# Hybrid block: paged attention, SSD state-space scan and two gated FFNs

A Trainium2 kernel in Tile, and a series of changes to it. Each change is traced through the code, then its result is given.

The kernel carries 576 token columns (512 prompt, 64 sample) through a first FFN, a mixer of attention and a chunked state-space scan, and a second FFN. Products with the weight matrices run on TensorE as three matmuls of high and low parts in `mm3`, with PSUM banks drained by VectorE and ScalarE. Attention runs per head pair and per sample, and closures in `beside` compute gate tiles into `thD` and `zD` between samples. The scan works through four groups; each chunk uses the running log decay both as rows of `cumD` and as transposed columns in `TT`. Tagged pool slots and tracked reads and writes order the engines, and DRAM tiles carry intermediate values between phases.

## The inputs

The reference program's inputs, by name, type and shape:

~~~text
x_prompt: float32 [1, 512, 1024]
x_sample: float32 [8, 8, 1024]
cache_k: float32 [1, 160, 128, 4, 64]
cache_v: float32 [1, 160, 128, 4, 64]
cache_logf: float32 [1, 160, 128, 16]
state_ssm: float32 [1, 8, 32, 64, 128]
state_conv: float32 [1, 8, 3, 3072]
page_table: int32 [8, 16]
ffn1_norm: float32 [1, 1024]
ffn1_w_gate: float32 [1, 1024, 2816]
ffn1_w_up: float32 [1, 1024, 2816]
ffn1_w_down: float32 [1, 2816, 1024]
mix_norm: float32 [1, 1024]
w_in: float32 [1, 1024, 8752]
conv_w: float32 [1, 4, 3072]
conv_b: float32 [1, 3072]
dt_bias: float32 [1, 32]
a_log: float32 [1, 32]
d_skip: float32 [1, 32]
ssd_norm: float32 [1, 2048]
q_norm: float32 [1, 64]
k_norm: float32 [1, 64]
b_f: float32 [1, 16]
w_ssd_proj: float32 [1, 2048, 1024]
w_attn_proj: float32 [1, 1024, 1024]
w_out: float32 [1, 1024, 1024]
ffn2_norm: float32 [1, 1024]
ffn2_w_gate: float32 [1, 1024, 2816]
ffn2_w_up: float32 [1, 1024, 2816]
ffn2_w_down: float32 [1, 2816, 1024]
~~~

## The kernel

This version passes the check below. Parts that the changes do not touch are left out, as marked.

~~~python
from contextlib import ExitStack
import numpy as np
import concourse.bass as bass
import concourse.tile as tile
from concourse import mybir
F32 = mybir.dt.float32
F32R = mybir.dt.float32r
I32 = mybir.dt.int32
AF = mybir.ActivationFunctionType
ALU = mybir.AluOpType
AX = mybir.AxisListType
PSUM = bass.MemoryType.PSUM
DRAM = bass.MemoryType.DRAM
P = 128
OFFSET = 3000
D = 1024
NP = 512
NS = 64
NT = NP + NS
HT = NT // 2
B = 8
T = 8
DFF = 2816
NF = DFF // P
DSSM = 2048
CONV = 3072
NPG = 16
NPOOL = 160
EPS = 1e-6
BIG = 1e30
CZ, CX, CB, CC, CDT = 0, 2048, 4096, 4608, 5120
CQ, CK, CV, CF, CGS, CGA = 5152, 6176, 6432, 6688, 6704, 7728
_o = 0
COFF = {}
# ... lines 35 to 38 left out
NCONST = _o
def constants():
    c = np.zeros((P, NCONST), np.float32)
    def put(n, a):
        o, w = COFF[n]
        c[: a.shape[0], o:o + w] = a
# ... lines 45 to 61 left out
    put("scan", np.concatenate([np.tile(row_a, (32, 1)), np.tile(row_c, (16, 1))]) * 1.0)
# ... lines 63 to 68 left out
def ap3(ap, offset, dims):
    return bass.AP(tensor=ap.tensor, offset=ap.offset + offset, ap=[list(d) for d in dims])
def build(ctx, tc, A, O):
    nc = tc.nc
    uid = [0]
    def tl(pool, shape, dt=F32, tag=None, bufs=None):
        uid[0] += 1
        kw = {} if bufs is None else {"bufs": bufs}
        return pool.tile(shape, dt, tag=tag, name=f"{tag}_{uid[0]}", **kw)
    def pool(name, bufs=1, **kw):
        return tc.tile_pool(name=name, bufs=bufs, **kw)
    mm = nc.tensor.matmul
    act = nc.scalar.activation
    V = nc.vector
    G = nc.gpsimd
# ... lines 84 to 94 left out
    def C(n, rows=P):
        o, w = COFF[n]
        return cst[:rows, o - P:o - P + w]
    def bank(tag, bufs=None):
        return tl(sp, [P, 512], tag=tag, bufs=bufs)
    def tr():
        return bank("tr", 2)
    def sm():
        return bank("mm", 2)
    def pv():
        return bank("pv", 2)
    wide = [True, 0]
    def acc():
        wide[1] += 1
        if wide[0] and wide[1] % 2:
            return pv()[:, :HT]
        return tl(accp, [P, 512], tag="acc")[:, :HT]
    def soon():
        return tc.high_priority(offset=OFFSET)
    def hs(half):
        return slice(half * HT, (half + 1) * HT)
    def stage(src, k0, nk, c0, ncol, q=nc.sync):
        st = tl(wp, [P, nk, ncol], tag="stage", bufs=4)
        q.dma_start(out=st, in_=src[k0 * P:(k0 + nk) * P, c0:c0 + ncol].rearrange("(k p) c -> p k c", p=P))
        return st
    turn = [0]
    share = [0]
    def split(view, nk, m=P):
        hi = tl(wp, [P, nk, m], F32R, tag="whi", bufs=4)
        lo = tl(wp, [P, nk, m], F32R, tag="wlo", bufs=4)
        turn[0] += 1
        e = G if share[0] and turn[0] % share[0] == 0 else V
        with soon():
            act(hi, view, AF.Copy)
            e.tensor_tensor(lo, view, hi.bitcast(F32), ALU.subtract)
        return hi, lo
    class Cols:
        def __init__(self, src, c0, k0=0, nk=8, width=256):
            self.src, self.c0, self.k0, self.nk, self.width = src, c0, k0, nk, width
            self.at = None
        def load(self, j, queues=(nc.sync, nc.sync, nc.sync)):
            per = self.width // P
            if self.at != j // per:
                self.at = j // per
                self.st = []
                for k in range(0, self.nk, 4):
                    n = min(4, self.nk - k)
                    self.st.append((n, stage(self.src, self.k0 + k, n, self.c0 + self.at * self.width, self.width, queues[k // 4])))
            return self
        def get(self, j):
            per = self.width // P
            self.load(j)
            o = (j % per) * P
            w = []
            for n, st in self.st:
                hi, lo = split(st[:, :, o:o + P], n)
                w += [(hi[:, i, :], lo[:, i, :]) for i in range(n)]
            return w
    def mm3(out, w, xs, half, first=True, last=True):
        n = len(w)
        for i, ((hi, lo), (xh, xl)) in enumerate(zip(w, xs)):
            a, b = xh[:, hs(half)], xl[:, hs(half)]
            mm(out, lhsT=hi, rhs=a, start=first and i == 0, stop=False)
            mm(out, lhsT=hi, rhs=b, start=False, stop=False)
            mm(out, lhsT=lo, rhs=a, start=False, stop=last and i == n - 1)
    def hilo(hp, view, tagh, tagl, scale=None, n=NT, bufs=None):
        hi = tl(hp, [P, n], F32R, tag=tagh, bufs=bufs)
        lo = tl(hp, [P, n], F32R, tag=tagl, bufs=bufs)
        if scale is None:
            act(hi, view, AF.Copy)
            V.tensor_tensor(lo, view, hi.bitcast(F32), ALU.subtract)
        else:
            act(hi, view, AF.Copy, scale=scale)
            V.scalar_tensor_tensor(lo, view, scale, hi.bitcast(F32), ALU.mult, ALU.subtract)
        return hi, lo
# ... lines 170 to 182 left out
    def spread(y, base, r):
        t = tr()
        for c in range(4):
            mm(t[:, c * P:(c + 1) * P], lhsT=y[:, c:c + 1].to_broadcast([P, P]), rhs=ident, start=True, stop=True)
        act(r[:, :NP], t, AF.Copy)
        t = sm()
        if base:
            mm(t[:, :NS], lhsT=y[:, 4:5].to_broadcast([P, P]), rhs=ident[:, NS:], start=True, stop=True)
        else:
            mm(t[:, :NS], lhsT=y[:NS, 4:5].to_broadcast([NS, P]), rhs=ident[:NS, :NS], start=True, stop=True)
        act(r[:, NP:], t[:, :NS], AF.Copy)
        return r
    def rowscale(s, inv, r):
        with soon():
            t = tr()
            mm(t, lhsT=C("one"), rhs=s[:, :NP], start=True, stop=True)
            t2 = sm()
            mm(t2[:, :NS], lhsT=C("one"), rhs=s[:, NP:], start=True, stop=True)
            V.transpose(r[:, :NP], t)
            V.transpose(r[:, NP:], t2[:, :NS])
            x = tl(tp, [P, NT // 32], tag="rsx", bufs=1)
            V.tensor_scalar(x, r.rearrange("p (b t) -> p b t", t=32)[:, :, 0], inv, EPS, ALU.mult, ALU.add)
            y = rsqrt(x, NT // 32)
            V.transpose(r, y.unsqueeze(2).to_broadcast([P, NT // 32, 32]))
            return r
    class Norm:
        def __init__(self, wcol, sqp=None, xsp=xp):
            self.wcol, self.xs, self.n, self.sqp, self.xsp = wcol, [], 0, sqp, xsp
        def add(self, h, squares=True):
            k = self.n
            self.xs.append(hilo(self.xsp, h, "xh", "xl", scale=P1[:, self.wcol + k:self.wcol + k + 1]))
            self.n += 1
            if not squares:
                return
            if k == 0:
                self.s = tl(self.sqp, [P, NT], tag="ssq", bufs=1)
                act(self.s, h, AF.Square)
            else:
                q = tl(tp, [P, NT], tag="sq", bufs=1)
                act(q, h, AF.Square)
                G.tensor_tensor(self.s, self.s, q, ALU.add)
        def finish(self):
            self.r = rowscale(self.s, 1.0 / D, tl(tp, [P, NT], tag="rbc", bufs=1))
    def silu_half(out, hv, rp):
        n = hv.shape[-1]
        for o0 in range(0, n, HT):
            th = tl(rp, [P, HT], tag="th", bufs=2)
            act(th, hv[:, o0:o0 + HT], AF.Tanh)
            V.scalar_tensor_tensor(out[:, o0:o0 + HT], th, 1.0, hv[:, o0:o0 + HT], ALU.add, ALU.mult)
    hD = tl(dram, [P, 8, NT], tag="hD")
    scD = tl(dram, [P, 24, 24], tag="scD")
# ... lines 234 to 236 left out
    decD = tl(dram, [32, B], tag="decD")
    mattD = tl(dram, [P, 8, NT], tag="mattD")
    thD = tl(dram, [P, 16, NT], tag="thD")
    zD = tl(dram, [P, 16, NT], tag="zD")
    def ffn(nrm, cg, wu, wd, hts, done):
        cu = Cols(wu, 0)
        with pool("hid", reuse_waits="tile") as hidp, pool("ffnt", bufs=2, reuse_waits="tile") as fp:
            for lo_f, hi_f in ((0, 12), (12, NF)):
                hid = []
# ... lines 246 to 271 left out
                for j in range(8):
# ... lines 273 to 279 left out
                    if hi_f == NF:
                        done(j)
    with pool("h1", reuse_waits="tile") as hp:
        hts = [tl(hp, [P, NT], tag=f"h{k}") for k in range(8)]
        nrm1 = Norm(0)
        with pool("xin", side="right", reuse_waits="tile") as xi:
            su = xi
            xin = [tl(xi, [P, D], tag=f"xin{c}") for c in range(5)]
# ... lines 288 to 321 left out
            nrm1.r = spread(rsqrt(x0, 5), 0, tl(tp, [P, NT], tag="rbc", bufs=1))
        with pool("setup2", side="right", reuse_waits="tile") as su:
            q = nc.scalar
            r1 = tl(su, [66, P], tag="r1")
            def rows(o, ap, n):
                q.dma_start(out=r1[o:o + n, :], in_=ap.rearrange("o (k p) -> (o k) p", p=P))
# ... lines 328 to 382 left out
            q.dma_start(out=scD, in_=scT)
        with pool("lg", side="right", reuse_waits="tile") as lp:
            pcol = tl(lp, [P, 1], I32, tag="pcol")
            nc.scalar.dma_start(out=pcol, in_=A["page_table"].rearrange("b n -> (b n)").unsqueeze(1))
# ... lines 387 to 410 left out
        def done1(j):
            nrm2.add(hts[j])
            nc.scalar.dma_start(out=hD[:, j, :], in_=hts[j])
# ... lines 414 to 419 left out
    def gate_tile(gc, j, to):
        w = gc.get(j)
        th = tl(mixp, [P, NT], tag="kf", bufs=2)
        for half in range(2):
            a = acc()
            mm3(a, w, xs, half)
            with soon():
                V.scalar_tensor_tensor(th[:, hs(half)], a, 0.5, rbc[:, hs(half)], ALU.mult, ALU.mult)
        act(th, th, AF.Tanh)
        nc.scalar.dma_start(out=thD[:, to, :], in_=th)
    mixes = ExitStack()
    mixp = mixes.enter_context(pool("mix", reuse_waits="tile"))
    dtT, acsT = [], []
    TT = [tl(mixp, [P, 96], tag=f"TT{c}") for c in range(5)]
    with pool("dtf", side="right", reuse_waits="tile") as dp:
# ... lines 435 to 442 left out
        for half in range(2):
            a = pv()
            mm3(a[:48, :HT], w, xs, half)
            with soon():
                V.tensor_tensor(x0[:, hs(half)], a[:48, :HT], rbc[:48, hs(half)], ALU.mult)
        V.tensor_scalar(x0, x0, C("sgn", 48), bb, ALU.mult, ALU.add)
        e = tl(dp, [48, NT], tag="e")
        act(e, x0, AF.Abs)
        act(e, e, AF.Exp, scale=-1.0)
        w1 = tl(dp, [48, NT], tag="w1")
        V.tensor_scalar(w1, e, 1.0, None, ALU.add)
        ln = tl(dp, [48, NT], tag="ln")
        act(ln, w1, AF.Ln)
        d1 = tl(dp, [48, NT], tag="d1")
        V.scalar_tensor_tensor(d1, w1, 1.0, e, ALU.subtract, ALU.subtract, reverse1=True)
        act(w1, ln, AF.Exp, scale=-1.0)
        V.tensor_tensor(d1, d1, w1, ALU.mult)
        V.tensor_tensor(ln, ln, d1, ALU.add)
        T3 = tl(dp, [96, NT], tag="T3")
        G.memset(T3, 0.0)
        V.scalar_tensor_tensor(T3[:48], x0, 0.0, ln, ALU.max, ALU.add)
        val = tl(dp, [48, NT], tag="val")
        V.tensor_scalar(val, T3[:48], al, None, ALU.mult)
        cum = tl(dp, [48, NT], tag="cum")
        scm = tl(dp, [48, NT], tag="scm")
        nc.scalar.dma_start(out=scm, in_=A["consts"][:48, nkeep:nkeep + NT])
        V.tensor_tensor_scan(cum, scm, val, 0.0, ALU.mult, ALU.add)
        nc.scalar.dma_start(out=cumD, in_=cum)
        V.tensor_scalar(T3[32:48], T3[32:48], -1.0, None, ALU.mult)
        V.tensor_copy(T3[64:96], cum[:32])
        for c in range(5):
            n = P if c < 4 else NS
            t = tr()
            nc.tensor.transpose(t[:n, :96], T3[:, c * P:c * P + n], ident[:96, :96])
            V.tensor_copy(TT[c][:n], t[:n, :96])
            nc.scalar.dma_start(out=acsD[c * P:c * P + n], in_=TT[c][:n, 64:96])
            dst = O["logf_p"].rearrange("a b s h -> (a b s) h")[c * P:(c + 1) * P] if c < 4 else O["logf_s"].rearrange("a b s h -> (a b s) h")
            nc.scalar.dma_start(out=dst, in_=TT[c][:n, 32:48])
        dec = tl(dp, [32, B], tag="dec")
        act(dec, cum[:32, NP:].rearrange("h (b t) -> h b t", t=T)[:, :, T - 1], AF.Exp)
        nc.scalar.dma_start(out=decD, in_=dec)
    decp = tl(mixp, [P, 16, B], tag="decp")
    for e in range(2):
        nc.scalar.dma_start(out=decp[e * 64:(e + 1) * 64], in_=ap3(decD, e * B, [(0, 64), (2 * B, 16), (1, B)]))
    qyp = ExitStack()
    yp = qyp.enter_context(pool("qy", reuse_waits="tile"))
    with pool("att", side="right", reuse_waits="tile") as ap:
        def project(w, out):
            for half in range(2):
                a = acc()
                mm3(a, w, xs, half)
                with soon():
                    V.tensor_tensor(out[:, hs(half)], a, rbc[:, hs(half)], ALU.mult)
        hp_, hq_ = pv(), sm()
        nhead = [0]
        def squares(kf):
            j = nhead[0]
            nhead[0] += 1
            sq = tl(tp, [P, NT], tag="sq", bufs=1)
            act(sq, kf, AF.Square)
            w = C("hE")[:, 18 - 2 * j:38 - 2 * j]
            mm(hp_[:20], lhsT=w, rhs=sq[:, :NP], start=j == 0, stop=j == 9)
            mm(hq_[:20, :NS], lhsT=w, rhs=sq[:, NP:], start=j == 0, stop=j == 9)
        def headnorm(kf, j, wcol, out):
            w = P1[:, wcol:wcol + 1]
            sel = tl(ap, [20, 2, 64], tag="bias", bufs=4)
            G.tensor_copy(sel, ident[:20, 2 * j:2 * j + 2].unsqueeze(2).to_broadcast([20, 2, 64]))
            sel = sel.rearrange("k e m -> k (e m)")
            t = tr()
            mm(t, lhsT=sel, rhs=hr[:, :NP], start=True, stop=True)
            V.scalar_tensor_tensor(out[:, :NP], kf[:, :NP], w, t, ALU.mult, ALU.mult)
            t = tr()
            mm(t[:, :NS], lhsT=sel, rhs=hr[:, NP:], start=True, stop=True)
            V.scalar_tensor_tensor(out[:, NP:], kf[:, NP:], w, t[:, :NS], ALU.mult, ALU.mult)
# ... lines 517 to 603 left out
        def prompt_pair(p, g):
            q = qt[p * 4 + g]
            ob = pv()
            cbs = []
            for e in range(2):
                h = (2 * p + e) * 4 + g
                cb = tl(ap, [P, NP], tag="bias", bufs=4)
                nc.sync.dma_start(out=cb, in_=ap3(cumD, (32 + h) * NT, [(0, P), (1, NP)]))
                cbs.append(cb)
            for i in range(3, -1, -1):
                n = (i + 1) * P
                ss = []
                for e in range(2):
                    G.tensor_tensor(cbs[e][:, i * P:n], cbs[e][:, i * P:n], cm, ALU.add)
                    ss.append(sm())
                    mm(ss[e][:, :n], lhsT=q[e * 64:(e + 1) * 64, i * P:(i + 1) * P], rhs=khat[p][e * 64:(e + 1) * 64, :n],
                       start=True, stop=True)
                pts = []
                for e in range(2):
                    lt = tl(ap, [P, 512], tag="L", bufs=4)
                    mn = tl(tp, [P, 1], tag="mn", bufs=4)
                    V.tensor_tensor_reduce(lt[:, :n], cbs[e][:, :n], ss[e][:, :n], 1.0, 3e38, ALU.add, ALU.min, mn)
                    sum_ = tl(tp, [P, 1], tag="sum", bufs=4)
                    act(lt[:, :n], lt[:, :n], AF.Exp, bias=mn, scale=-1.0, accum_out=sum_)
                    V.reciprocal(sum_, sum_)
                    V.tensor_scalar(lt[:, :n], lt[:, :n], sum_, None, ALU.mult)
                    t = sm()
                    for j in range(i + 1):
                        nc.tensor.transpose(t[:, j * P:(j + 1) * P], lt[:, j * P:(j + 1) * P], ident)
                    ptt = tl(ap, [P, 512], tag="PT", bufs=3)
                    V.tensor_copy(ptt[:, :n], t[:, :n])
                    pts.append(ptt)
                for j in range(i + 1):
                    for e in range(2):
                        kv = 2 * p + e
                        mm(ob[e * 64:(e + 1) * 64, i * P:(i + 1) * P], lhsT=vtok[j][:, kv * 64:(kv + 1) * 64],
                           rhs=pts[e][:, j * P:(j + 1) * P], start=j == 0, stop=j == i)
            y = tl(yp, [P, NT], tag="qy", bufs=10)
            act(y[:, :NP], ob, AF.Copy)
            return y
        ksrc = A["cache_k"].rearrange("o n (s u) k d -> (o n s) (u k d)", u=4)
        vsrc = A["cache_v"].rearrange("o n (s u) k d -> (o n s) (u k d)", u=4)
        ys = tl(ap, [P, 2, 4, NS], tag="ys")
        def gather(tag, src, b, q):
            k = tl(ap, [P, 4, 256], tag=tag, bufs=4)
            G.indirect_dma_start(out=k.rearrange("p u c -> p (u c)"), out_offset=None, in_=src,
                                 in_offset=bass.IndirectOffsetOnAxis(ap=pidx[:, b, q:q + 1], axis=0))
            return k
        def sample(b):
            mx = tl(tp, [P, 5], tag="mxs")
            lts = []
            for jq in range(4):
                kk = gather("kk", ksrc, b, jq)
                kT = []
                for p in range(2):
                    kT.append(tl(ap, [P, 512], tag="kT", bufs=3))
                    t = tl(accp, [P, 512], tag="acc") if b >= 5 else tr()
                    for i in range(4):
                        nc.tensor.transpose(t[:, i * P:(i + 1) * P], kk[:, i, p * P:(p + 1) * P], ident)
                    act(kT[p], t, AF.Copy)
                s = tr()
                for kv in range(4):
                    mm(s[kv * 32:(kv + 1) * 32, :], lhsT=qz[:, kv // 2, b, kv % 2].rearrange("d g t -> d (g t)"),
                       rhs=kT[kv // 2], start=True, stop=True)
                pb = tl(ap, [P, 512], tag="pb", bufs=2)
                nc.sync.dma_start(out=pb, in_=ap3(pastD, b * 16 * NPG * P + jq * 512, [(NPG * P, 16), (0, T), (1, 512)]))
                lt = tl(ap, [P, 512], tag="Ls", bufs=8)
                V.tensor_tensor_reduce(lt.rearrange("p (u e) -> p u e", u=4), pb.rearrange("p (e u) -> p u e", u=4),
                                       s.rearrange("p (u e) -> p u e", u=4), 1.0, mx[:, jq - 1:jq] if jq else 3e38,
                                       ALU.add, ALU.min, mx[:, jq:jq + 1])
                lts.append(lt)
            s = tr()
            for kv in range(4):
                mm(s[kv * 32:(kv + 1) * 32, :NS], lhsT=qz[:, kv // 2, b, kv % 2].rearrange("d g t -> d (g t)"),
                   rhs=khs[kv // 2], start=True, stop=True)
            ln_ = tl(ap, [P, NS], tag="Ln", bufs=1)
            V.tensor_tensor_reduce(ln_, newb[:, b, :], s[:, :NS], 1.0, mx[:, 3:4], ALU.add, ALU.min, mx[:, 4:5])
            sums = tl(tp, [P, 5], tag="sums")
            for jq in range(4):
                act(lts[jq], lts[jq], AF.Exp, bias=mx[:, 4:5], scale=-1.0, accum_out=sums[:, jq:jq + 1])
            act(ln_, ln_, AF.Exp, bias=mx[:, 4:5], scale=-1.0, accum_out=sums[:, 4:5])
            rs = tl(tp, [P, 3], tag="rs")
            V.tensor_reduce(rs[:, 0:1], sums, AX.X, ALU.add)
# ... lines 687 to 709 left out
            for e in range(2):
                V.tensor_scalar(oz[:, e, :], ob[:, :64], rs[:, 1 + e:2 + e], None, ALU.mult)
            t = tr()
            nc.tensor.transpose(t[:, :P], oz.rearrange("r e d -> r (e d)"), ident)
            tv = t[:, :P].rearrange("d (p e g t) -> d p e g t", p=2, e=2, g=4)
# ... lines 715 to 717 left out
        def silu_z(j):
            w = zc.get(j)
            zr = tl(mixp, [P, NT], tag="kf", bufs=2)
            for half in range(2):
                a = acc()
                mm3(a, w, xs, half)
                with soon():
                    V.scalar_tensor_tensor(zr[:, hs(half)], a, 0.5, rbc[:, hs(half)], ALU.mult, ALU.mult)
            th = tl(tp, [P, NT], tag="sq", bufs=1)
            act(th, zr, AF.Tanh)
            V.scalar_tensor_tensor(zr, th, 1.0, zr, ALU.add, ALU.mult)
            nc.scalar.dma_start(out=zD[:, j, :], in_=zr)
        ga = Cols(win, CGA)
        beside = [lambda j=j: gate_tile(ga, j, j) for j in range(8)] + [lambda j=j: silu_z(j) for j in range(16)]
        yt = []
        for b in range(B):
            yt.append(prompt_pair(b // 4, b % 4))
            sample(b)
            for _ in range((6,6,6,6,0,0,0,0)[b]):
                beside.pop(0)()
        for p in range(2):
            for g in range(4):
                G.tensor_copy(yt[p * 4 + g][:, NP:], ys[:, p, g, :])
    xzs = ExitStack()
    xz = xzs.enter_context(pool("xz", side="right", reuse_waits="tile"))
    XR = [P, 3 + NP + B * (T + 3)]
    def conv_tile(ct, w, prev, out):
        xr = tl(xz, XR, tag="xr", bufs=2)
        xsamp = xr[:, 3 + NP:]
        G.memset(xr[:, :3], 0.0)
        G.tensor_copy(xsamp[:, :3 * B], prev)
        a = acc()
        mm3(a, w, xs, 0)
        with soon():
            V.tensor_tensor(xr[:, 3:3 + HT], a, rbc[:, hs(0)], ALU.mult)
        full = tl(accp, [P, 512], tag="acc")
        a = full[:, :HT]
        mm3(a, w, xs, 1)
        with soon():
            V.tensor_tensor(xr[:, 3 + HT:3 + NP], a[:, :NP - HT], rbc[:, HT:NP], ALU.mult)
        with soon():
            V.tensor_tensor(xsamp[:, 3 * B:].rearrange("p (t b) -> p b t", b=B), a[:, NP - HT:].rearrange("p (b t) -> p b t", t=T),
                            rbc[:, NP:].rearrange("p (b t) -> p b t", t=T), ALU.mult)
        n = 3 + (T + 3) * B
        with soon():
            t = full[:n, 512 - P:]
            nc.tensor.transpose(t, xr[:, NP:], ident)
            tt = tl(xz, [n, P], tag="tt", bufs=1)
            act(tt, t, AF.Copy)
        nc.scalar.dma_start(out=O["conv_p"][0, 0, :, ct * P:(ct + 1) * P], in_=tt[:3])
        for j in range(3):
            r = 3 + (T + j) * B
            nc.scalar.dma_start(out=O["conv_s"][0, :, j, ct * P:(ct + 1) * P], in_=tt[r:r + B])
        cv = tl(mixp, [P, NT], tag="kf", bufs=2)
        wc = lambda j: P2[:, j * 24 + ct:j * 24 + ct + 1]
        act(cv[:, :NP], xr[:, :NP], AF.Identity, bias=P1[:, 40 + ct:41 + ct], scale=wc(0))
        act(cv[:, NP:], xsamp[:, :NS], AF.Identity, bias=P1[:, 40 + ct:41 + ct], scale=wc(0))
        for j in range(1, 4):
            V.scalar_tensor_tensor(cv[:, :NP], xr[:, j:j + NP], wc(j), cv[:, :NP], ALU.mult, ALU.add)
            V.scalar_tensor_tensor(cv[:, NP:], xsamp[:, j * B:j * B + NS], wc(j), cv[:, NP:], ALU.mult, ALU.add)
        os = out[:, NP:].rearrange("p (b t) -> p t b", t=T)
        cs = cv[:, NP:].rearrange("p (t b) -> p t b", b=B)
        act(out[:, :NP], cv[:, :NP], AF.Tanh)
        act(os, cs, AF.Tanh)
        V.scalar_tensor_tensor(out[:, :NP], out[:, :NP], 1.0, cv[:, :NP], ALU.add, ALU.mult)
        V.scalar_tensor_tensor(os, os, 1.0, cs, ALU.add, ALU.mult)
    def group_in(g):
        scT = tl(xz, [P, 6, 24], tag="scT", bufs=2)
        nc.sync.dma_start(out=scT[:, :4, :], in_=scD[:, 4 * g:4 * g + 4, :])
        nc.sync.dma_start(out=scT[:, 4:, :], in_=ap3(scD, (16 + g) * 24, [scD.ap[0], (4 * 24, 2), (1, 24)]))
        bT = tl(xz, [P, NT], tag="bT", bufs=2)
        conv_tile(16 + g, Cols(win, CB + g * P, width=P).get(0), scT[:, 4, :], bT)
        cT = tl(xz, [P, NT], tag="cT", bufs=2)
        conv_tile(20 + g, Cols(win, CC + g * P, width=P).get(0), scT[:, 5, :], cT)
        xc = Cols(win, CX + g * 512)
        xg = tl(xz, [P, 4, NT], tag="xg", bufs=2)
        for i in range(4):
            conv_tile(4 * g + i, xc.get(i), scT[:, i, :], xg[:, i, :])
        return bT, cT, xg
    nxt = group_in(0)
    with qyp:
        with pool("yhl", reuse_waits="tile") as yhp:
            yhl = [hilo(yhp, y, "yh", "yl", bufs=8) for y in yt]
            wa = A["w_attn_proj"][0]
            for j in range(8):
                th = tl(mixp, [P, NT], tag="kf", bufs=2)
                nc.sync.dma_start(out=th, in_=thD[:, j, :])
                if j % 2 == 0:
                    sts = []
                    for p in range(2):
                        stg = tl(wp, [P, 4, 256], tag="stage", bufs=4)
                        for e in range(2):
                            nc.sync.dma_start(out=stg[e * 64:(e + 1) * 64],
                                              in_=ap3(wa, (p * 512 + e * 256) * D + j * P, [(D, 64), (64 * D, 4), (1, 256)]))
                        sts.append(stg)
                w = []
                for stg in sts:
                    hi, lo = split(stg[:, :, (j % 2) * P:(j % 2 + 1) * P], 4)
                    w += [(hi[:, i, :], lo[:, i, :]) for i in range(4)]
                mt = tl(tp, [P, NT], tag="sq", bufs=1)
                for half in range(2):
                    a = acc()
                    mm3(a, w, yhl, half)
                    with soon():
                        V.scalar_tensor_tensor(mt[:, hs(half)], th[:, hs(half)], 1.0, a, ALU.add, ALU.mult)
                nc.scalar.dma_start(out=mattD[:, j, :], in_=mt)
    sa = mixes.enter_context(pool("ssdacc", reuse_waits="tile"))
    with xzs, pool("ssd", side="right", reuse_waits="tile") as wk:
        accs = [tl(sa, [P, NT], tag=f"accs{j}") for j in range(8)]
        cz = tl(wk, [P, B, 32], tag="cz")
        lastb = tl(wk, [P, 5, 32], tag="h0", bufs=3)
        nc.scalar.dma_start(out=lastb[:, :4, :], in_=ap3(acsD, (P - 1) * 32, [(0, P), (P * 32, 4), (1, 32)]))
        nc.scalar.dma_start(out=lastb[:NS, 4, :], in_=ap3(acsD, (NP + T - 1) * 32, [(T * 32, B), (0, T), (1, 32)]))
        wdec = tl(mixp, [P, 5, 32], tag="wdec")
        for c in range(5):
            n = P if c < 4 else NS
            V.tensor_tensor(wdec[:n, c, :], lastb[:n, c, :], TT[c][:n, 64:96], ALU.subtract)
            act(wdec[:n, c, :], wdec[:n, c, :], AF.Exp)
            V.tensor_tensor(wdec[:n, c, :], wdec[:n, c, :], TT[c][:n, :32], ALU.mult)
        decb = tl(mixp, [P, 4, 32], tag="decb")
        act(decb, lastb[:, :4, :], AF.Exp)
        def group_scan(g, bT, cT, xg):
            G.memset(cz, 0.0)
            for h in range(2):
                G.tensor_copy(cz[:, 4 * h:4 * h + 4, h * T:(h + 1) * T],
                              cT[:, NP + h * 32:NP + (h + 1) * 32].rearrange("p (b t) -> p b t", t=T))
            ysq = tl(sa, [P, NT], tag="ssq", bufs=2)
            yhl = []
            def gate(o0, n):
                zt = tl(xz, [P, 4, P], tag="zt", bufs=1)[:, :, :n]
                nc.sync.dma_start(out=zt, in_=zD[:, 4 * g:4 * g + 4, o0:o0 + n])
                yv = xg[:, :, o0:o0 + n]
                G.tensor_tensor(yv, yv, zt, ALU.mult)
                q = tl(tp, [P, 4, P], tag="sq", bufs=1)[:, :, :n]
                act(q, yv, AF.Square)
                G.tensor_tensor(q[:, :2, :], q[:, :2, :], q[:, 2:, :], ALU.add)
                G.tensor_tensor(ysq[:, o0:o0 + n], q[:, 0, :], q[:, 1, :], ALU.add)
            def halves(half):
                for i in range(4):
                    if half == 0:
                        yhl.append((tl(wk, [P, NT], F32R, tag="ygh", bufs=4), tl(wk, [P, NT], F32R, tag="ygl", bufs=4)))
                    w = P1[:, 24 + 4 * g + i:25 + 4 * g + i]
                    hi, lo = yhl[i][0][:, hs(half)], yhl[i][1][:, hs(half)]
                    act(hi, xg[:, i, hs(half)], AF.Copy, scale=w)
                    V.scalar_tensor_tensor(lo, xg[:, i, hs(half)], w, hi.bitcast(F32), ALU.mult, ALU.subtract)
            def updates(x, bp):
                xh = tl(wk, [NS, 512], F32R, tag="hT", bufs=2)
                act(xh, x, AF.Copy)
                V.tensor_tensor(x, x, xh.bitcast(F32), ALU.subtract)
                bh = tl(wk, [NS, P], F32R, tag="cbm", bufs=3)
                act(bh, bp, AF.Copy)
                bl = tl(wk, [NS, P], tag="cbm", bufs=3)
                V.tensor_tensor(bl, bp, bh.bitcast(F32), ALU.subtract)
                res = []
                for h in range(2):
                    r = slice(32 * h, 32 * (h + 1))
                    xr = tl(wk, [96, 512], tag="h0", bufs=3)
                    br = tl(wk, [96, P], tag="br", bufs=1)
                    for k, (u, v) in enumerate(((xh.bitcast(F32), bh.bitcast(F32)), (xh.bitcast(F32), bl), (x, bh.bitcast(F32)))):
                        nc.sync.dma_start(out=xr[32 * k:32 * (k + 1)], in_=u[r])
                        nc.scalar.dma_start(out=br[32 * k:32 * (k + 1)], in_=v[r])
                    xs_ = tl(wk, [96, 512], F32R, tag="xs", bufs=2)
                    act(xs_, xr, AF.Copy)
                    bs = tl(wk, [96, 4, P], F32R, tag="bs", bufs=2)
                    G.tensor_tensor(bs, br.unsqueeze(1).to_broadcast([96, 4, P]), C("kb", 96).unsqueeze(2).to_broadcast([96, 4, P]), ALU.mult)
                    res.append((xs_, bs))
                return res
            def chunk(c, hst):
                n = P if c < 4 else NS
                o0 = c * P
                s = sm()
                mm(s[:n, :n], lhsT=bT[:, o0:o0 + n], rhs=cT[:, o0:o0 + n], start=True, stop=True)
                cbm = tl(wk, [P, P], tag="cbm", bufs=3)
                V.tensor_tensor(cbm[:n, :n], s[:n, :n], C("mT") if c < 4 else C("smT", NS), ALU.mult)
                abs_, dks = [], []
                for r0 in (0, 4):
                    ab = tl(wk, [P, 4, P], tag="ab", bufs=3)
                    abv = ab[:n, :, :n]
                    nc.sync.dma_start(out=abv, in_=ap3(cumD, (g * 8 + r0) * NT + o0, [(0, n), (NT, 4), (1, n)]))
                    dk = tl(wk, [P, 4, P], tag="dk", bufs=3)
                    dv = dk[:n, :, :n]
                    for r in range(4):
                        a0 = 64 + g * 8 + r0 + r
                        V.tensor_scalar(dv[:, r, :], abv[:, r, :], TT[c][:n, a0:a0 + 1], 0.0, ALU.subtract, ALU.min)
                    act(dv, dv, AF.Exp)
                    V.tensor_tensor(dv, dv, cbm[:n, :n].unsqueeze(1).to_broadcast([n, 4, n]), ALU.mult)
                    if 0 < c < 4:
                        act(ab, ab, AF.Exp)
                        G.tensor_tensor(ab, ab, cT[:, o0:o0 + P].unsqueeze(1).to_broadcast([P, 4, P]), ALU.mult)
                    abs_.append(ab)
                    dks.append(dk)
                t = sm()
                for i in range(4):
                    nc.tensor.transpose(t[:n, i * P:(i + 1) * P], xg[:, i, o0:o0 + n], ident)
                xdt = tl(wk, [P, 8, 64], tag="xdt", bufs=2)
                tv = t[:n].rearrange("s (r p) -> s r p", p=64)
                V.tensor_tensor(xdt[:n], tv, TT[c][:n, g * 8:(g + 1) * 8].unsqueeze(2).to_broadcast([n, 8, 64]), ALU.mult)
                xde = tl(wk, [P, 8, 64], tag="xde" if c < 4 else "hT", bufs=1 if c < 4 else 2)
                V.tensor_tensor(xde[:n], tv, wdec[:n, c, g * 8:(g + 1) * 8].unsqueeze(2).to_broadcast([n, 8, 64]), ALU.mult)
                t = sm()
                nc.tensor.transpose(t[:n, :P], bT[:, o0:o0 + n], ident)
                if c < 4:
                    bt = tl(wk, [P, P], tag="bt", bufs=1)
                    act(bt[:n], t[:n, :P], AF.Copy)
                else:
                    bt = updates(xde.rearrange("s r p -> s (r p)")[:NS], t[:NS, :P])
                yb = pv()
# ... lines 925 to 935 left out
            def carry(c, hst, xde, bt):
                s = sm()
                mm(s, lhsT=bt, rhs=xde.rearrange("s r p -> s (r p)"), start=True, stop=True)
                hn = tl(wk, [P, 8, 64], tag="hst", bufs=2)
                if c == 0:
                    act(hn.rearrange("n r p -> n (r p)"), s, AF.Copy)
                else:
                    G.tensor_tensor(hn, hst, decb[:, c, g * 8:(g + 1) * 8].unsqueeze(2).to_broadcast([P, 8, 64]), ALU.mult)
                    V.tensor_tensor(hn.rearrange("n r p -> n (r p)"), hn.rearrange("n r p -> n (r p)"), s, ALU.add)
                return hn
# ... lines 946 to 966 left out
            for c in range(4):
# ... lines 968 to 972 left out
                if c == 2:
                    halves(0)
            ea = tl(wk, [P, 4, NS], tag="xdt", bufs=2)
            for e in range(2):
                nc.sync.dma_start(out=ea[e * 64:(e + 1) * 64], in_=ap3(cumD, (g * 8 + e) * NT + NP, [(0, 64), (2 * NT, 4), (1, NS)]))
            act(ea, ea, AF.Exp)
            t = tr()
            for i in range(4):
                nc.tensor.transpose(t[:, i * P:(i + 1) * P], oo[:, i * P:(i + 1) * P], ident)
            for i in range(4):
                ev = ea[:, i, :].rearrange("p (h b t) -> p h b t", h=2, b=4)
                V.tensor_tensor(ev, t[:, i * P:(i + 1) * P].rearrange("p (b u) -> p b u", u=32)[:, :, :16]
                                .rearrange("p b (h t) -> p h b t", h=2), ev, ALU.mult)
            G.tensor_tensor(xg[:, :, NP:], xg[:, :, NP:], ea, ALU.add)
            gate(NP, NS)
            halves(1)
            t = tr()
            for i in range(4):
                nc.tensor.transpose(t[:, i * P:(i + 1) * P], hst[:, 2 * i:2 * i + 2, :].rearrange("n r p -> n (r p)"), ident)
            oo = tl(wk, [P, 512], tag="hT", bufs=2)
            act(oo, t, AF.Copy)
            nc.scalar.dma_start(out=ap3(O["ssm_p"][0, 0], g * 8 * 64 * P, [(P, P), (P * P, 4), (1, P)]),
                                in_=oo.rearrange("p (i n) -> p i n", n=P))
            return ysq, yhl
        def group_out(g, ysq, ys_):
            rg = rowscale(ysq, 1.0 / 512, ysq)
            cw = Cols(A["w_ssd_proj"][0], 0, k0=4 * g, nk=4)
            for j in range(8):
                w = cw.get(j)
                for half in range(2):
                    a = acc()
                    mm3(a, w, ys_, half)
                    if g == 0:
                        with soon():
                            V.tensor_tensor(accs[j][:, hs(half)], a, rg[:, hs(half)], ALU.mult)
                    else:
                        u = tl(wk, [P, HT], tag="u", bufs=2)
                        V.tensor_tensor(u, a, rg[:, hs(half)], ALU.mult)
                        E = V if g == 3 else G
                        E.tensor_tensor(accs[j][:, hs(half)], accs[j][:, hs(half)], u, ALU.add)
        gs = Cols(win, CGS)
        late = iter(range(8))
        for g in range(4):
            cur = nxt
            gated = group_scan(g, *cur)
            if g < 3:
                nxt = group_in(g + 1)
            for _ in range((2, 0, 0, 6)[g]):
                j = next(late)
                gate_tile(gs, j, 8 + j)
            group_out(g, *gated)
        mhl = []
        for j in range(8):
            th = tl(xz, [P, NT], tag="cT" if j % 2 else "bT", bufs=2)
            nc.sync.dma_start(out=th, in_=thD[:, 8 + j, :])
            mt = tl(xz, XR, tag="xr", bufs=2)[:, :NT]
            nc.scalar.dma_start(out=mt, in_=mattD[:, j, :])
            V.scalar_tensor_tensor(th, th, 1.0, accs[j], ALU.add, ALU.mult)
            (G if j < 7 else V).tensor_tensor(th, th, mt, ALU.add)
            mhl.append(hilo(xp, th, "xh", "xl"))
    hp2 = ctx.enter_context(pool("h2", side="right", reuse_waits="tile"))
    hts = [tl(hp2, [P, NT], tag=f"h{k}") for k in range(8)]
    x2p = ctx.enter_context(pool("x2", bufs=8, side="right", reuse_waits="tile"))
    with mixes:
        with pool("mg", reuse_waits="tile") as mg:
            for j in range(8):
                nc.scalar.dma_start(out=hts[j], in_=hD[:, j, :])
            wide[0] = True
            co = Cols(A["w_out"][0], 0)
            nrm3 = Norm(16, mg, x2p)
            for j in range(8):
                w = co.get(j)
                for half in range(2):
                    a = acc()
                    mm3(a, w, mhl, half)
                    hv = hts[j][:, hs(half)]
                    with soon():
                        V.scalar_tensor_tensor(hv, a, 0.5, hv, ALU.mult, ALU.add)
                nrm3.add(hts[j])
            nrm3.finish()
            share[0] = 0
    with pool("out", bufs=2, reuse_waits="tile") as op:
        def done2(j):
            o = tl(op, [P, 5, P], tag="out")
            t = tr()
            for c in range(4):
                nc.tensor.transpose(t[:, c * P:(c + 1) * P], hts[j][:, c * P:(c + 1) * P], ident)
            act(o[:, :4, :].rearrange("p c d -> p (c d)"), t, AF.Copy)
            t = sm()
            nc.tensor.transpose(t[:NS, :P], hts[j][:, NP:], ident)
            V.tensor_copy(o[:NS, 4, :], t[:NS, :P])
            nc.scalar.dma_start(out=O["y_p"][0, :, j * P:(j + 1) * P].rearrange("(c p) d -> p c d", p=P), in_=o[:, :4, :])
            nc.sync.dma_start(out=O["y_s"].rearrange("b t d -> (b t) d")[:, j * P:(j + 1) * P], in_=o[:NS, 4, :])
        ffn(nrm3, Cols(A["ffn2_w_gate"][0], 0), A["ffn2_w_up"][0], A["ffn2_w_down"][0], hts, done2)
_INS = ["x_prompt", "x_sample", "cache_k", "cache_v", "cache_logf", "state_ssm", "state_conv", "page_table",
        "ffn1_norm", "ffn1_w_gate", "ffn1_w_up", "ffn1_w_down", "mix_norm", "w_in", "conv_w", "conv_b",
        "dt_bias", "a_log", "d_skip", "ssd_norm", "q_norm", "k_norm", "b_f", "w_ssd_proj", "w_attn_proj", "w_out",
        "ffn2_norm", "ffn2_w_gate", "ffn2_w_up", "ffn2_w_down"]
_OUTS = [("y_p", (1, 512, 1024)), ("y_s", (8, 8, 1024)), ("k_p", (1, 1, 512, 4, 64)), ("v_p", (1, 1, 512, 4, 64)),
# ... lines 1072 to 1074 left out
def program(inputs):
# ... lines 1076 to 1078 left out
    for name in _INS + ["consts"]:
        v = constants() if name == "consts" else np.ascontiguousarray(inputs[name])
        arrays[f"in_{name}_dram"] = v
        a[name] = nc.dram_tensor(f"in_{name}_dram", v.shape, mybir.dt.from_np(v.dtype), kind="ExternalInput").ap()
    for i, (name, shape) in enumerate(_OUTS):
        o[name] = nc.dram_tensor(f"out_{i}_dram", shape, F32, kind="ExternalOutput").ap()
# ... lines 1085 to 1087 left out
def kernel(**inputs):
    from concourse.bass_utils import run_bass_kernel_spmd
    nc, arrays = program(inputs)
    r = run_bass_kernel_spmd(nc, [arrays], core_ids=[0])
    return tuple(r.results[0][f"out_{i}_dram"] for i in range(len(_OUTS)))
~~~

## The check

Each version is built for the chip and then run in the instruction-level simulator with its race detector on. The run must end, and the outputs must be finite and agree with the reference within bounds. A version can fail by a data race (a PSUM bank conflict among them), a semaphore race, a deadlock, NaN or inf, wrong values, a read of memory that it has not written, or a refusal by the build. The simulator fills memory that was never written with NaN and refuses most reads of bytes that still belong to an earlier tile. Tile gives a tile its slot at its first write; tiles of one tag take their slots in the order in which the code first writes them, while other ready work may be reordered; a deadlock over slots is found when the kernel is built.

## Change 1, to the kernel above

~~~diff
--- before.py
+++ after.py
@@ -206,11 +206,11 @@
             V.transpose(r, y.unsqueeze(2).to_broadcast([P, NT // 32, 32]))
             return r
     class Norm:
-        def __init__(self, wcol, sqp=None, xsp=xp):
-            self.wcol, self.xs, self.n, self.sqp, self.xsp = wcol, [], 0, sqp, xsp
+        def __init__(self, wcol, sqp=None):
+            self.wcol, self.xs, self.n, self.sqp = wcol, [], 0, sqp
         def add(self, h, squares=True):
             k = self.n
-            self.xs.append(hilo(self.xsp, h, "xh", "xl", scale=P1[:, self.wcol + k:self.wcol + k + 1]))
+            self.xs.append(hilo(xp, h, "xh", "xl", scale=P1[:, self.wcol + k:self.wcol + k + 1]))
             self.n += 1
             if not squares:
                 return
@@ -469,7 +469,7 @@
         V.tensor_tensor_scan(cum, scm, val, 0.0, ALU.mult, ALU.add)
         nc.scalar.dma_start(out=cumD, in_=cum)
         V.tensor_scalar(T3[32:48], T3[32:48], -1.0, None, ALU.mult)
-        V.tensor_copy(T3[64:96], cum[:32])
+        V.tensor_scalar(T3[64:96], cum[:32], -1.0, None, ALU.mult)
         for c in range(5):
             n = P if c < 4 else NS
             t = tr()
@@ -657,7 +657,7 @@
                 kT = []
                 for p in range(2):
                     kT.append(tl(ap, [P, 512], tag="kT", bufs=3))
-                    t = tl(accp, [P, 512], tag="acc") if b >= 5 else tr()
+                    t = tr()
                     for i in range(4):
                         nc.tensor.transpose(t[:, i * P:(i + 1) * P], kk[:, i, p * P:(p + 1) * P], ident)
                     act(kT[p], t, AF.Copy)
@@ -733,16 +733,15 @@
         for b in range(B):
             yt.append(prompt_pair(b // 4, b % 4))
             sample(b)
-            for _ in range((6,6,6,6,0,0,0,0)[b]):
-                beside.pop(0)()
         for p in range(2):
             for g in range(4):
                 G.tensor_copy(yt[p * 4 + g][:, NP:], ys[:, p, g, :])
+        for f in beside:
+            f()
     xzs = ExitStack()
     xz = xzs.enter_context(pool("xz", side="right", reuse_waits="tile"))
-    XR = [P, 3 + NP + B * (T + 3)]
     def conv_tile(ct, w, prev, out):
-        xr = tl(xz, XR, tag="xr", bufs=2)
+        xr = tl(xz, [P, 3 + NP + B * (T + 3)], tag="xr", bufs=2)
         xsamp = xr[:, 3 + NP:]
         G.memset(xr[:, :3], 0.0)
         G.tensor_copy(xsamp[:, :3 * B], prev)
@@ -831,17 +830,17 @@
         wdec = tl(mixp, [P, 5, 32], tag="wdec")
         for c in range(5):
             n = P if c < 4 else NS
-            V.tensor_tensor(wdec[:n, c, :], lastb[:n, c, :], TT[c][:n, 64:96], ALU.subtract)
+            V.tensor_tensor(wdec[:n, c, :], TT[c][:n, 64:96], lastb[:n, c, :], ALU.subtract)
             act(wdec[:n, c, :], wdec[:n, c, :], AF.Exp)
             V.tensor_tensor(wdec[:n, c, :], wdec[:n, c, :], TT[c][:n, :32], ALU.mult)
         decb = tl(mixp, [P, 4, 32], tag="decb")
-        act(decb, lastb[:, :4, :], AF.Exp)
+        act(decb, lastb[:, :4, :], AF.Exp, scale=-1.0)
         def group_scan(g, bT, cT, xg):
             G.memset(cz, 0.0)
             for h in range(2):
                 G.tensor_copy(cz[:, 4 * h:4 * h + 4, h * T:(h + 1) * T],
                               cT[:, NP + h * 32:NP + (h + 1) * 32].rearrange("p (b t) -> p b t", t=T))
-            ysq = tl(sa, [P, NT], tag="ssq", bufs=2)
+            ysq = tl(wk, [P, NT], tag="ssq", bufs=2)
             yhl = []
             def gate(o0, n):
                 zt = tl(xz, [P, 4, P], tag="zt", bufs=1)[:, :, :n]
@@ -898,9 +897,8 @@
                     dv = dk[:n, :, :n]
                     for r in range(4):
                         a0 = 64 + g * 8 + r0 + r
-                        V.tensor_scalar(dv[:, r, :], abv[:, r, :], TT[c][:n, a0:a0 + 1], 0.0, ALU.subtract, ALU.min)
-                    act(dv, dv, AF.Exp)
-                    V.tensor_tensor(dv, dv, cbm[:n, :n].unsqueeze(1).to_broadcast([n, 4, n]), ALU.mult)
+                        act(dv[:, r, :], abv[:, r, :], AF.Exp, bias=TT[c][:n, a0:a0 + 1])
+                    V.scalar_tensor_tensor(dv, dv, 1.0, cbm[:n, :n].unsqueeze(1).to_broadcast([n, 4, n]), ALU.min, ALU.mult)
                     if 0 < c < 4:
                         act(ab, ab, AF.Exp)
                         G.tensor_tensor(ab, ab, cT[:, o0:o0 + P].unsqueeze(1).to_broadcast([P, 4, P]), ALU.mult)
@@ -995,6 +993,7 @@
                                 in_=oo.rearrange("p (i n) -> p i n", n=P))
             return ysq, yhl
         def group_out(g, ysq, ys_):
+            E = V if g == 3 else G
             rg = rowscale(ysq, 1.0 / 512, ysq)
             cw = Cols(A["w_ssd_proj"][0], 0, k0=4 * g, nk=4)
             for j in range(8):
@@ -1008,7 +1007,6 @@
                     else:
                         u = tl(wk, [P, HT], tag="u", bufs=2)
                         V.tensor_tensor(u, a, rg[:, hs(half)], ALU.mult)
-                        E = V if g == 3 else G
                         E.tensor_tensor(accs[j][:, hs(half)], accs[j][:, hs(half)], u, ALU.add)
         gs = Cols(win, CGS)
         late = iter(range(8))
@@ -1017,29 +1015,28 @@
             gated = group_scan(g, *cur)
             if g < 3:
                 nxt = group_in(g + 1)
-            for _ in range((2, 0, 0, 6)[g]):
+            for _ in range((2,0,0,6)[g]):
                 j = next(late)
                 gate_tile(gs, j, 8 + j)
             group_out(g, *gated)
-        mhl = []
-        for j in range(8):
-            th = tl(xz, [P, NT], tag="cT" if j % 2 else "bT", bufs=2)
-            nc.sync.dma_start(out=th, in_=thD[:, 8 + j, :])
-            mt = tl(xz, XR, tag="xr", bufs=2)[:, :NT]
-            nc.scalar.dma_start(out=mt, in_=mattD[:, j, :])
-            V.scalar_tensor_tensor(th, th, 1.0, accs[j], ALU.add, ALU.mult)
-            (G if j < 7 else V).tensor_tensor(th, th, mt, ALU.add)
-            mhl.append(hilo(xp, th, "xh", "xl"))
     hp2 = ctx.enter_context(pool("h2", side="right", reuse_waits="tile"))
     hts = [tl(hp2, [P, NT], tag=f"h{k}") for k in range(8)]
-    x2p = ctx.enter_context(pool("x2", bufs=8, side="right", reuse_waits="tile"))
     with mixes:
         with pool("mg", reuse_waits="tile") as mg:
+            mhl = []
+            for j in range(8):
+                th = tl(xp, [P, NT], tag="xh")
+                nc.sync.dma_start(out=th, in_=thD[:, 8 + j, :])
+                mt = tl(xp, [P, NT], tag="xl")
+                nc.scalar.dma_start(out=mt, in_=mattD[:, j, :])
+                V.scalar_tensor_tensor(th, th, 1.0, accs[j], ALU.add, ALU.mult)
+                V.tensor_tensor(th, th, mt, ALU.add)
+                mhl.append(hilo(mg, th, "mh", "ml", bufs=8))
             for j in range(8):
                 nc.scalar.dma_start(out=hts[j], in_=hD[:, j, :])
             wide[0] = True
             co = Cols(A["w_out"][0], 0)
-            nrm3 = Norm(16, mg, x2p)
+            nrm3 = Norm(16, mg)
             for j in range(8):
                 w = co.get(j)
                 for half in range(2):
~~~

The change stores the negated cumulative decay in `T3[64:96]`, rewrites its readers, clamps `dk` after the exponential, runs `beside` after the sample loop, and moves `ysq`, `mhl` and the norm tiles between pools. Two things are to be checked: whether every reader of `TT` and `acsD` applies the sign now stored, and whether `xp` has free `xh` and `xl` slots for each new tile in turn.

`T3[64:96]` now holds `-cum`, and `TT` and `acsD` both take it from there, while `cumD` is written from `cum` itself. `wdec` forms `TT` minus `lastb`, which is the last sum minus the current one. `decb` takes `scale=-1.0`, and `dk` adds `TT` as a bias to `abv`. The printed readers all carry the right sign.

`xs` keeps eight `xh`/`xl` pairs live together, so each tag has eight slots or more. Their `mm3` readers stand above the `mhl` loop, and `th` and `mt` are consumed into `mg` before `nrm3` asks for slots.

What decides is the clamp. In `dk`, partition s and column l get the exponent `cum_l - cum_s`, which is positive for l below s. Tokens 0 and 127 lie 127 steps apart; a mean step of 0.7 gives 88.9, above 88.7, the logarithm of the largest fp32. `act(dv[:, r, :], abv[:, r, :], AF.Exp, bias=TT[c][:n, a0:a0 + 1])` has no bound and writes inf. `ALU.min` with 1.0 follows only afterwards. In arithmetic the min of inf and 1.0 is 1.0, so only the check's rule on inf is broken.

Verdict: it produces NaN or inf.

Result: the version produced NaN or inf.

~~~text
NonfiniteError: dt.float32@ab_2259_12273_set+256:[[512, 128], [1, 128]]_acted has 435 nonfinite elements, 2.655029296875%
~~~

## Change 2, to the kernel above

~~~diff
--- before.py
+++ after.py
@@ -1017,29 +1017,28 @@
             gated = group_scan(g, *cur)
             if g < 3:
                 nxt = group_in(g + 1)
-            for _ in range((2, 0, 0, 6)[g]):
+            for _ in range((2,0,0,6)[g]):
                 j = next(late)
                 gate_tile(gs, j, 8 + j)
             group_out(g, *gated)
-        mhl = []
-        for j in range(8):
-            th = tl(xz, [P, NT], tag="cT" if j % 2 else "bT", bufs=2)
-            nc.sync.dma_start(out=th, in_=thD[:, 8 + j, :])
-            mt = tl(xz, XR, tag="xr", bufs=2)[:, :NT]
-            nc.scalar.dma_start(out=mt, in_=mattD[:, j, :])
-            V.scalar_tensor_tensor(th, th, 1.0, accs[j], ALU.add, ALU.mult)
-            (G if j < 7 else V).tensor_tensor(th, th, mt, ALU.add)
-            mhl.append(hilo(xp, th, "xh", "xl"))
     hp2 = ctx.enter_context(pool("h2", side="right", reuse_waits="tile"))
     hts = [tl(hp2, [P, NT], tag=f"h{k}") for k in range(8)]
-    x2p = ctx.enter_context(pool("x2", bufs=8, side="right", reuse_waits="tile"))
     with mixes:
         with pool("mg", reuse_waits="tile") as mg:
+            mhl = []
+            for j in range(8):
+                th = tl(xp, [P, NT], tag="xh")
+                nc.sync.dma_start(out=th, in_=thD[:, 8 + j, :])
+                mt = tl(xp, [P, NT], tag="xl")
+                nc.scalar.dma_start(out=mt, in_=mattD[:, j, :])
+                V.scalar_tensor_tensor(th, th, 1.0, accs[j], ALU.add, ALU.mult)
+                V.tensor_tensor(th, th, mt, ALU.add)
+                mhl.append(hilo(mg, th, "mh", "ml", bufs=8))
             for j in range(8):
                 nc.scalar.dma_start(out=hts[j], in_=hD[:, j, :])
             wide[0] = True
             co = Cols(A["w_out"][0], 0)
-            nrm3 = Norm(16, mg, x2p)
+            nrm3 = Norm(16, mg)
             for j in range(8):
                 w = co.get(j)
                 for half in range(2):
~~~

The change builds `mhl` inside pool `mg` after `xzs` closes, loads `th` and `mt` into `xp` tiles, and puts the `nrm3` tiles in `xp` instead of `x2p`. Two things are to be checked: whether the `xh` and `xl` slots are released by their earlier readers before each new first write, and whether `accs` stays allocated and `mg` fits in SBUF while `mhl` is built.

`xs` holds eight `xh`/`xl` pairs that `mm3` reads together, so each tag has eight slots or more. The last readers of `xs` are the six `gate_tile` calls at g = 3, written above the new loop. For its slot, each `th` and `mt` load therefore waits for matmuls already in the code. `th` is last read by `hilo`, and `mt` by `V.tensor_tensor(th, th, mt, ALU.add)`. The products go to `mh` and `ml`, eight slots for eight tiles each. When `nrm3.add` first writes its pairs, the `xp` slots it needs depend only on those earlier reads, so no circle forms.

`accs` lies in `sa`, entered on `mixes`, and `with mixes:` encloses `mg`; `accs` stays allocated throughout. A [128, 576] fp32 tile takes 2,304 bytes per partition. `mg` gains 16 of them, 36,864 bytes, and the removed `x2` held exactly 16. With the same other pools open, the total is unchanged, and `mg` closes before `ffn`. The arithmetic on `th` and `mt` is the same as before.

Verdict: it passes the check.

Result: the version passed the check.

## Change 3, to the kernel above

~~~diff
--- before.py
+++ after.py
@@ -469,7 +469,7 @@
         V.tensor_tensor_scan(cum, scm, val, 0.0, ALU.mult, ALU.add)
         nc.scalar.dma_start(out=cumD, in_=cum)
         V.tensor_scalar(T3[32:48], T3[32:48], -1.0, None, ALU.mult)
-        V.tensor_copy(T3[64:96], cum[:32])
+        V.tensor_scalar(T3[64:96], cum[:32], -1.0, None, ALU.mult)
         for c in range(5):
             n = P if c < 4 else NS
             t = tr()
@@ -657,7 +657,7 @@
                 kT = []
                 for p in range(2):
                     kT.append(tl(ap, [P, 512], tag="kT", bufs=3))
-                    t = tl(accp, [P, 512], tag="acc") if b >= 5 else tr()
+                    t = tr()
                     for i in range(4):
                         nc.tensor.transpose(t[:, i * P:(i + 1) * P], kk[:, i, p * P:(p + 1) * P], ident)
                     act(kT[p], t, AF.Copy)
~~~

The change writes the negated `cum` into `T3[64:96]` and takes the transpose bank in `sample` from `tr()` for every `b`. Two things are to be checked: whether the `tr` slots are released in time for both the `kT` transposes and the score tiles `s`, and whether `wdec`, `decb` and `dk` each combine the values from `TT` and `acsD` with the sign now stored.

Each `jq` step takes three `tr` tiles from two slots: two for `kT` and one for `s`. The first `kT` bank is released by `act(kT[p], t, AF.Copy)`, which needs only its own transposes and a free `kT` slot. The write of `s` can then take that slot, and `V.tensor_tensor_reduce` releases it. `kT` has three slots for two live tiles, so the banks circulate without a circle.

`TT[c][:, 64:96]` and `acsD` now hold `-cum`, and `lastb` is loaded from `acsD`. No reader is altered. `wdec` forms `lastb` minus `TT`, the negative of the intended exponent. `dk` subtracts `TT`, which gives `cum_l + cum_s`. `act(decb, lastb[:, :4, :], AF.Exp)` takes the exponential of `-cum` at each chunk's last token, a positive sum over 128 steps. A mean step of 0.7 makes it 89.6, above the fp32 limit of 88.7, and the result is inf.

The exponential in `wdec` grows in the same way, but it also waits for a VectorE subtraction. `decb` needs only the loaded `lastb`, so its read of that tile can be met first.

Verdict: it produces NaN or inf.

Result: the version produced NaN or inf.

~~~text
NonfiniteError: dt.float32@h0_2230_12168_set:[[160, 128], [1, 128]]_acted has 2560 nonfinite elements, 15.625%
~~~

## Change 4, on top of change 2

~~~diff
--- before.py
+++ after.py
@@ -206,11 +206,11 @@
             V.transpose(r, y.unsqueeze(2).to_broadcast([P, NT // 32, 32]))
             return r
     class Norm:
-        def __init__(self, wcol, sqp=None, xsp=xp):
-            self.wcol, self.xs, self.n, self.sqp, self.xsp = wcol, [], 0, sqp, xsp
+        def __init__(self, wcol, sqp=None):
+            self.wcol, self.xs, self.n, self.sqp = wcol, [], 0, sqp
         def add(self, h, squares=True):
             k = self.n
-            self.xs.append(hilo(self.xsp, h, "xh", "xl", scale=P1[:, self.wcol + k:self.wcol + k + 1]))
+            self.xs.append(hilo(xp, h, "xh", "xl", scale=P1[:, self.wcol + k:self.wcol + k + 1]))
             self.n += 1
             if not squares:
                 return
@@ -469,7 +469,7 @@
         V.tensor_tensor_scan(cum, scm, val, 0.0, ALU.mult, ALU.add)
         nc.scalar.dma_start(out=cumD, in_=cum)
         V.tensor_scalar(T3[32:48], T3[32:48], -1.0, None, ALU.mult)
-        V.tensor_copy(T3[64:96], cum[:32])
+        V.tensor_scalar(T3[64:96], cum[:32], -1.0, None, ALU.mult)
         for c in range(5):
             n = P if c < 4 else NS
             t = tr()
@@ -657,7 +657,7 @@
                 kT = []
                 for p in range(2):
                     kT.append(tl(ap, [P, 512], tag="kT", bufs=3))
-                    t = tl(accp, [P, 512], tag="acc") if b >= 5 else tr()
+                    t = tr()
                     for i in range(4):
                         nc.tensor.transpose(t[:, i * P:(i + 1) * P], kk[:, i, p * P:(p + 1) * P], ident)
                     act(kT[p], t, AF.Copy)
@@ -738,11 +738,12 @@
         for p in range(2):
             for g in range(4):
                 G.tensor_copy(yt[p * 4 + g][:, NP:], ys[:, p, g, :])
+        for f in beside:
+            f()
     xzs = ExitStack()
     xz = xzs.enter_context(pool("xz", side="right", reuse_waits="tile"))
-    XR = [P, 3 + NP + B * (T + 3)]
     def conv_tile(ct, w, prev, out):
-        xr = tl(xz, XR, tag="xr", bufs=2)
+        xr = tl(xz, [P, 3 + NP + B * (T + 3)], tag="xr", bufs=2)
         xsamp = xr[:, 3 + NP:]
         G.memset(xr[:, :3], 0.0)
         G.tensor_copy(xsamp[:, :3 * B], prev)
@@ -831,11 +832,11 @@
         wdec = tl(mixp, [P, 5, 32], tag="wdec")
         for c in range(5):
             n = P if c < 4 else NS
-            V.tensor_tensor(wdec[:n, c, :], lastb[:n, c, :], TT[c][:n, 64:96], ALU.subtract)
+            V.tensor_tensor(wdec[:n, c, :], TT[c][:n, 64:96], lastb[:n, c, :], ALU.subtract)
             act(wdec[:n, c, :], wdec[:n, c, :], AF.Exp)
             V.tensor_tensor(wdec[:n, c, :], wdec[:n, c, :], TT[c][:n, :32], ALU.mult)
         decb = tl(mixp, [P, 4, 32], tag="decb")
-        act(decb, lastb[:, :4, :], AF.Exp)
+        act(decb, lastb[:, :4, :], AF.Exp, scale=-1.0)
         def group_scan(g, bT, cT, xg):
             G.memset(cz, 0.0)
             for h in range(2):
@@ -995,6 +996,7 @@
                                 in_=oo.rearrange("p (i n) -> p i n", n=P))
             return ysq, yhl
         def group_out(g, ysq, ys_):
+            E = V if g == 3 else G
             rg = rowscale(ysq, 1.0 / 512, ysq)
             cw = Cols(A["w_ssd_proj"][0], 0, k0=4 * g, nk=4)
             for j in range(8):
@@ -1008,7 +1010,6 @@
                     else:
                         u = tl(wk, [P, HT], tag="u", bufs=2)
                         V.tensor_tensor(u, a, rg[:, hs(half)], ALU.mult)
-                        E = V if g == 3 else G
                         E.tensor_tensor(accs[j][:, hs(half)], accs[j][:, hs(half)], u, ALU.add)
         gs = Cols(win, CGS)
         late = iter(range(8))
~~~

The change negates the cumulative decay in `T3[64:96]`, adapts `wdec` and `decb`, adds a loop over `beside` after the sample loop, and returns `Norm` and the `kT` transposes to `xp` and `tr()`. Two things are to be checked: whether each `beside` closure runs exactly once across both loops, and whether `dk` subtracts or adds `TT` in keeping with the sign now stored.

`beside` starts with 8 + 16 = 24 closures. The loop over `(6,6,6,6,0,0,0,0)[b]` pops 24 of them within the first four samples. `for f in beside:` then meets an empty list and issues nothing, so each closure runs exactly once.

`T3[64:96]` now holds `-cum`, and so do `TT` and `acsD`. `wdec` is rewritten as `TT` minus `lastb`, and `decb` has `scale=-1.0`, so both keep their meaning and the carried state is right. `cumD` was stored from `cum`, so `abv` keeps the plain sign. The `dk` line is untouched: `V.tensor_scalar(dv[:, r, :], abv[:, r, :], TT[c][:n, a0:a0 + 1], 0.0, ALU.subtract, ALU.min)`.

Its exponent is therefore `cum_l + cum_s` where `cum_l - cum_s` is meant. On the diagonal l = s the exponent should be 0 and the factor 1; it is now twice `cum_s`, a negative number. Both sums are negative, so the result stays finite. Every in-chunk weight is scaled by exp(2 `cum_s`), which reaches `y_p` and `y_s` through `xg` and `accs`, while `ssm_p` takes its decay from `wdec` and `decb` alone.

Verdict: it gives wrong values.

Result: the version gave wrong values.

~~~text
output 0 (1, 512, 1024): relative error 4.141e-01 (under 2e-2 is asked for); farthest at (0, 34, 963): -48.20194625854492 for 32.211299896240234
output 1 (8, 8, 1024): relative error 3.450e-01 (under 2e-2 is asked for); farthest at (1, 5, 238): -30.466697692871094 for 35.68222427368164
output 2 (1, 1, 512, 4, 64): relative error 1.282e-06 (under 2e-2 is asked for); farthest at (0, 0, 201, 0, 20): -127.86294555664062 for -127.86260986328125
output 3 (1, 1, 512, 4, 64): relative error 1.277e-06 (under 2e-2 is asked for); farthest at (0, 0, 289, 3, 33): -1.8401747941970825 for -1.8401674032211304
output 4 (1, 1, 512, 16): relative error 2.818e-06 (under 2e-2 is asked for); farthest at (0, 0, 68, 5): -0.4754181504249573 for -0.4754224121570587
[cut]
~~~
